# A change to a kernel

A Trainium2 kernel in Tile for eight cores. Each change is traced through the code before it is run; then its result is given, and at the end why.

## The inputs

From the reference program:

~~~python
D_MODEL = 1024
BATCH = 1
SEQ = 512
DEPTH = 1
GRID_W = 64
CTX_LEN = 256
D_INNER = 2 * D_MODEL
HEAD_DIM = 64
N_HEADS = D_INNER // HEAD_DIM
N_GROUPS = 8
HPG = N_HEADS // N_GROUPS
D_STATE = 128
SSM_CONV = 4
SSM_PAD = (2, 1)
CHUNK = 128
D_CONF = D_MODEL
CONF_KERNEL = 31
CONF_PAD = (CONF_KERNEL // 2, CONF_KERNEL // 2)
EPS = 1e-6
GN = N_GROUPS * D_STATE
X_END = D_INNER
B_END = X_END + GN
C_END = B_END + GN
DT_END = C_END + 2 * N_HEADS
Z_END = DT_END + D_INNER
GLU_END = Z_END + 2 * D_CONF
CG_END = GLU_END + D_CONF
IN_COLS = CG_END + 2 * D_MODEL
kernel_name = 'hybrid_ssd_conformer_prefix_block'
_first_inputs = setup_float32
_narrow_inputs = setup_float32
~~~

The reference program's inputs, by name, type and shape, before any split over the cores:

~~~text
x: bfloat16 [1, 512, 1024]
c: bfloat16 [1, 1024]
ctx: bfloat16 [1, 256, 1024]
c_ctx: bfloat16 [1024]
w_mod: bfloat16 [1, 1024, 3072]
b_mod: bfloat16 [1, 3072]
norm_w: bfloat16 [1, 1024]
w_in: bfloat16 [1, 1024, 11328]
ssm_conv_w: bfloat16 [1, 4, 4096]
ssm_conv_b: bfloat16 [1, 4096]
dt_bias: bfloat16 [1, 2, 32]
a_log: bfloat16 [1, 2, 32]
d_skip: bfloat16 [1, 32]
ssm_norm_w: bfloat16 [1, 2048]
w_out_ssm: bfloat16 [1, 2048, 1024]
conf_conv_w: bfloat16 [1, 31, 1024]
conf_conv_b: bfloat16 [1, 1024]
conf_ln_w: bfloat16 [1, 1024]
conf_ln_b: bfloat16 [1, 1024]
w_out_conf: bfloat16 [1, 1024, 1024]
w_out: bfloat16 [1, 1024, 1024]
final_norm_w: bfloat16 [1024]
~~~

## The kernel

This version passes the check below.

~~~python
from contextlib import ExitStack
import concourse.bass as bass
import concourse.tile as tile
from concourse.libnrt import PhysicalAddress, get_dma_mask_from_physical, logical_to_physical_core_id
from concourse import mybir
BF = mybir.dt.bfloat16
F32 = mybir.dt.float32
AF = mybir.ActivationFunctionType
ALU = mybir.AluOpType
SH = ("core_a", "core_b", "hbm")
GROUPS = [list(range(8))]
EPS = 1e-6
def input_shard_spec():
    return {
        "x": (None, SH, None),
        "ctx": (None, SH, None),
        "dt_bias": (None, None, SH),
        "a_log": (None, None, SH),
        "d_skip": (None, SH),
        "ssm_norm_w": (None, SH),
        "conf_conv_w": (None, None, SH),
        "conf_conv_b": (None, SH),
        "conf_ln_w": (None, SH),
        "conf_ln_b": (None, SH),
    }
def kernel(tc, ins, outs):
    nc = tc.nc
    V, S, G, T = nc.vector, nc.scalar, nc.gpsimd, nc.tensor
    out = outs[0]
    NS = mybir.DependencyInfo(mybir.DependencyClass.NoSync, mybir.DependencyReason.DATA)
    SY = mybir.DependencyInfo(mybir.DependencyClass.Sync, mybir.DependencyReason.DATA)
    with ExitStack() as st:
        sb = st.enter_context(tc.sbuf_pool(name="sb", bufs=1))
        wk = st.enter_context(tc.sbuf_pool(name="wk", bufs=2))
        psA = st.enter_context(tc.psum_pool(name="psA", bufs=8))
        st.enter_context(tc.manual_schedule())
        def bank(shape, dt=F32):
            return psA.tile(shape, dt, name="pa", tag="a")
        act_set = S.preload_act_table_set
        act = S.activation
        modall = [sb.tile([128, 8, 2], F32, name=f"modall{j}") for j in range(2)]
        gr = sb.tile([128, 8, 128], BF, name="gr")
        stall = sb.tile([128, 8, 24], F32, name="stall")
        tgA = [sb.tile([128, 8, 64], BF, name=f"tgA{b}") for b in range(2)]
        uA = sb.tile([128, 8, 64], BF, name="uA")
        ynA = [sb.tile([128, 8, 64], BF, name=f"ynA{h}") for h in range(2)]
        fall = [sb.tile([128, 8, 256], BF, name=f"fall{h}") for h in range(2)]
        xcA = sb.tile([128, 8, 256], BF, name="xcA")
        shared = [*modall, gr, stall, *tgA, uA, *ynA, *fall, xcA]
        cc = st.enter_context(tc.collective(replica_groups=GROUPS, shared_outs=[t[:] for t in shared], sems=len(shared) + 5))
        xA = [t[:].rearrange("p r f -> p (r f)").rearrange("p (i r f) -> p i r f", i=2, r=8)[:, i] for t in fall for i in range(2)]
        sems = list(cc.sems)
        ALL = dict(repeat="R p f -> S p R f")
        SCAT = dict(rearrange="R p S f -> S p R f")
        def send(dst, src, mode):
            sem = sems.pop(0)
            cc.remote_dma_broadcast_einops(dst[:], src, remote_sem=sem, **mode)
            cc.wait_inc(sem, 16, acquire=[dst[:]])
        PR = sb.tile([8, 128], BF, name="PR")
        PR2 = sb.tile([40, 128], BF, name="PR2")
        G.dma_start(out=PR2[0:8, :], in_=ins["norm_w"][0].rearrange("(k p) -> k p", p=128))
        xb = sb.tile([96, 1024], BF, name="xb")
        S.dma_start(out=xb[0:64, :], in_=ins["x"][0])
        S.dma_start(out=xb[64:96, :], in_=ins["ctx"][0])
        S.dma_start(out=PR[0:8, :], in_=ins["c"][0].rearrange("(k p) -> k p", p=128))
        act_set("natural_log_exp_and_others")
        psync = nc.sync.partition_id()
        wmv = ins["w_mod"][0].rearrange("(k p) c -> p k c", p=128)
        wmod = sb.tile([128, 8, 256], BF, name="wmod", tag="tM")
        wmg = sb.tile([128, 8, 128], BF, name="wmg")
        nc.sync.dma_start(out=wmod[:], in_=wmv[:, :, bass.ds(psync * 256, 256)])
        nc.sync.dma_start(out=PR2[8:32, :], in_=ins["b_mod"][0].rearrange("(k p) -> k p", p=128))
        nc.sync.dma_start(out=PR2[32:40, :], in_=ins["c_ctx"][:].rearrange("(k p) -> k p", p=128))
        wv = ins["w_in"][0].rearrange("(k p) c -> p k c", p=128)
        wx = sb.tile([128, 8, 256], BF, name="wx", tag="tWX")
        wxv = wv[:, :, bass.ds(psync * 256, 256)]
        nc.sync.dma_start(out=wx[:], in_=wxv)
        def wload(name, base, mul, n):
            w = sb.tile([128, 8, n], BF, name=name, tag="t" + name.upper())
            src = wv[:, :, bass.ds(psync * mul + base, n)] if mul else wv[:, :, base:base + n]
            return w, nc.sync.dma_start(out=w[:], in_=src)
        P2 = sb.tile([64, 128], BF, name="P2")
        nc.sync.dma_start(out=P2[0:31, :], in_=ins["conf_conv_w"][0])
        nc.sync.dma_start(out=P2[31:32, :], in_=ins["conf_conv_b"][:, :])
        nc.sync.dma_start(out=P2[32:33, :], in_=ins["conf_ln_w"][:, :])
        nc.sync.dma_start(out=P2[33:34, :], in_=ins["conf_ln_b"][:, :])
        nc.sync.dma_start(out=P2[34:36, :], in_=ins["ssm_norm_w"][0].rearrange("(k p) -> k p", p=128))
        small = sb.tile([128, 20], BF, name="small")
        nc.sync.dma_start(out=small[:, 0:8], in_=ins["dt_bias"][0].rearrange("a b -> (a b)").partition_broadcast(128))
        nc.sync.dma_start(out=small[:, 8:16], in_=ins["a_log"][0].rearrange("a b -> (a b)").partition_broadcast(128))
        ident = sb.tile([128, 128], BF, name="ident")
        G.memset(ident[:], 0.0)
        G.affine_select(out=ident[:], in_=ident[:], compare_op=ALU.not_equal, fill=1.0, base=0,
                        pattern=[[-1, 128]], channel_multiplier=1)
        CWr = sb.tile([8, 512], BF, name="CWr")
        cw = ins["ssm_conv_w"][0]
        cb = ins["ssm_conv_b"]
        ones = sb.tile([128, 128], BF, name="ones")
        onesf = sb.tile([128, 128], F32, name="onesf")
        eps = sb.tile([128, 1], F32, name="eps")
        V.memset(eps[:], EPS)
        V.memset(ones[:], 1.0)
        V.memset(onesf[:], 1.0)
        inv256 = sb.tile([128, 128], BF, name="inv256")
        V.memset(inv256[:], 1.0 / 256)
        mhalf = sb.tile([128, 8], F32, name="mhalf")
        V.memset(mhalf[:], -0.5)
        RP = sb.tile([128, 2, 4, 776], BF, name="RP", tag="tRP")
        for lo, hi in ((0, 2), (514, 518), (774, 776)):
            V.memset(RP[:, :, :, lo:hi], 0.0)
        pvec = nc.vector.partition_id()
        PC = sb.tile([128, 36], F32, name="PC")
        wcol = sb.tile([128, 4, 8], BF, name="wcol")
        Up = sb.tile([128, 512], BF, name="Up", tag="tUP")
        R = sb.tile([128, 4, 752], BF, name="R", tag="tR")
        Rv = R[:].rearrange("p j (a b) -> p (j a) b", b=94)
        V.memset(Rv[:, :, 0:15], 0.0)
        V.memset(Rv[:, :, 76:94], 0.0)
        V.memset(wcol[96:128, :, 7:8], 0.0)
        def tri(name, dt, cm, step, op):
            m = sb.tile([128, 128], dt, name=name)
            G.affine_select(out=m[:], in_=(onesf if dt == F32 else ones)[:], compare_op=op, fill=0.0, base=0,
                            pattern=[[step, 128]], channel_multiplier=cm)
            return m
        Qf = tri("Qf", BF, -1, 1, ALU.is_ge)
        Qb = tri("Qb", BF, 1, -1, ALU.is_ge)
        Pf = tri("Pf", BF, 1, -1, ALU.is_gt)
        Pb = tri("Pb", BF, -1, 1, ALU.is_gt)
        I4 = sb.tile([128, 32], BF, name="I4")
        G.tensor_tensor(out=I4[:], in0=ident[:, 0:32], in1=ident[:, 32:64], op=ALU.add)
        for q in range(2, 4):
            G.tensor_tensor(out=I4[:], in0=I4[:], in1=ident[:, 32 * q:32 * q + 32], op=ALU.add)
        ppool = nc.gpsimd.partition_id()
        wu = bank([128, 128])
        def warm(n):
            for _ in range(n):
                T.matmul(wu[:], lhsT=ones[:], rhs=ones[:], start=True, stop=True)
        warm(28)
        pr_ps = bank([128, 128], BF)
        T.transpose(pr_ps[:, 0:8], PR[:], ident[0:8, 0:8])
        warm(11)
        md_ps = bank([128, 2, 2])
        mod1 = [sb.tile([128, 2], F32, name=f"mod1_{j}") for j in range(2)]
        ms = sb.tile([96, 2], F32, name="ms")
        rstd = sb.tile([96, 1], F32, name="rstd")
        xn = sb.tile([96, 96], BF, name="xn")
        jk = sb.tile([96, 1024], BF, name="jk", tag="tJK")
        hT = sb.tile([128, 8, 768], BF, name="hT", tag="tH")
        sc = sb.tile([128, 2, 8], BF, name="sc")
        Ax = sb.tile([128, 2, 8], F32, name="Ax")
        Sx = sb.tile([128, 2, 8], F32, name="Sx")
        PRT = sb.tile([128, 40], F32, name="PRT")
        def silu_in(j, src):
            ce = sb.tile([128, 8], F32, name=f"ce{j}")
            act(ce[:], src, AF.Exp, scale=-1.0)
            return ce
        def silu_out(j, ce, src):
            V.tensor_scalar(out=ce[:], in0=ce[:], scalar1=1.0, scalar2=None, op0=ALU.add)
            V.reciprocal(ce[:], ce[:])
            V.tensor_tensor(out=sc[:, j, :], in0=ce[:], in1=src, op=ALU.mult)
        def mod_mm(j):
            for b in range(2):
                for k in range(8):
                    T.matmul(md_ps[:, b, j:j + 1], lhsT=wmod[:, k, 128 * b:128 * b + 128], rhs=sc[:, j, k:k + 1],
                             start=(k == 0), stop=(k == 7))
        act(jk[:, 0:496], xb[:, 0:496], AF.Square, scale=1.0 / 32, accum_out=ms[:, 0:1])
        V.scalar_tensor_tensor(out=jk[:, 496:1024], in0=xb[:, 496:1024], scalar=1.0 / 1024, in1=xb[:, 496:1024],
                               op0=ALU.mult, op1=ALU.mult, accum_out=ms[:, 1:2])
        V.tensor_scalar(out=ms[:, 1:2], in0=ms[:, 1:2], scalar1=EPS, scalar2=None, op0=ALU.add)
        c0 = silu_in(0, pr_ps[:, 0:8])
        silu_out(0, c0, pr_ps[:, 0:8])
        act(rstd[:], ms[:, 0:1], AF.Ln, bias=ms[:, 1:2])
        act(rstd[:], rstd[:], AF.Exp, scale=-0.5)
        V.tensor_scalar(out=xn[:], in0=ident[0:96, 0:96], scalar1=rstd[:], scalar2=None, op0=ALU.mult)
        xps = [bank([128, 4, 96]) for _ in range(2)]
        xs = [sb.tile([128, n, 64], BF, name=f"xs{n}") for n in (1, 3, 4)]
        xc = sb.tile([128, 8, 32], BF, name="xc")
        def x_turn(lo, hi):
            for k in range(lo, hi):
                T.matmul(xps[k // 4][:, k % 4, :], lhsT=xb[:, 128 * k:128 * k + 128], rhs=xn[:], start=True, stop=True)
        x_turn(0, 4)
        S.copy(xs[0][:], xps[0][:, 0:1, 0:64])
        S.copy(xs[1][:], xps[0][:, 1:4, 0:64])
        mod_mm(0)
        V.tensor_copy(mod1[0][:], md_ps[:, :, 0])
        x_turn(4, 8)
        S.copy(xs[2][:], xps[1][:, :, 0:64])
        T.transpose(pr_ps[:, 16:56], PR2[:], ident[0:40, 0:40])
        V.tensor_copy(PRT[:], pr_ps[:, 16:56])
        c1 = silu_in(1, PRT[:, 32:40])
        act(c1[:], c1[:], AF.Ln, bias=1.0)
        act(c1[:], c1[:], AF.Exp, scale=-1.0)
        V.tensor_scalar(out=PRT[:, 16:24], in0=PRT[:, 16:24], scalar1=1.0, scalar2=None, op0=ALU.add)
        for k, n, i, o in ((0, 1, 0, 0), (1, 1, 1, 0), (2, 2, 1, 1), (4, 2, 2, 0), (6, 2, 2, 2)):
            send(xA[k // 2][:, :, 64 * (k % 2):64 * (k % 2) + 64 * n], xs[i][:, o:o + n].rearrange("p k t -> p (k t)"), ALL)
            if k == 0:
                send(modall[0], mod1[0][:], ALL)
        G.dma_start(out=CWr[0:4, 0:256], in_=cw[:, bass.ds(ppool * 256, 256)])
        G.dma_start(out=CWr[4:5, 0:256], in_=cb[:, bass.ds(ppool * 256, 256)])
        for lo, src in ((0, cw), (4, cb)):
            n = src.shape[0]
            G.dma_start(out=CWr[lo:lo + n, 256:512].rearrange("t (j c) -> t j c", j=2),
                        in_=src[:, 2048:4096].rearrange("t (j c) -> t j c", j=2)[:, :, bass.ds(ppool * 128, 128)])
        def mod_coef(j):
            V.tensor_tensor(out=Ax[:, j, :], in0=modall[j][:, 4:8, :], in1=PRT[:, 16:24], op=ALU.add)
            V.tensor_tensor(out=Sx[:, j, :], in0=modall[j][:, 0:4, :], in1=PRT[:, 8:16], op=ALU.add)
            return V.tensor_tensor(out=Ax[:, j, :], in0=Ax[:, j, :], in1=PRT[:, 0:8], op=ALU.mult)
        def modulate(j, k, eng):
            if j == 0:
                dst = hT[:, k, 0:512].rearrange("p (r t) -> p r t", t=64)
                src = xA[k // 2].rearrange("p r (k t) -> p k r t", t=64)[:, k % 2]
            else:
                dst = hT[:, k, 512:768].rearrange("p (r t) -> p r t", t=32)
                src = xcA[:].rearrange("p r (k t) -> p k r t", t=32)[:, k]
            if eng == 0:
                return act(dst, src, AF.Identity, bias=Sx[:, j, k:k + 1], scale=Ax[:, j, k:k + 1])
            else:
                return V.tensor_scalar(out=dst, in0=src, scalar1=Ax[:, j, k:k + 1], scalar2=Sx[:, j, k:k + 1],
                                op0=ALU.mult, op1=ALU.add)
        i_coef = mod_coef(0)
        V.tensor_tensor(out=sc[:, 1, :], in0=c1[:], in1=PRT[:, 32:40], op=ALU.mult)
        warm(21)
        mod_mm(1)
        px = [bank([128, 512]) for _ in range(2)]
        for k in range(8):
            i_mod = modulate(0, k, k % 4 != 3)
            for b in range(2):
                T.matmul(px[b][:], lhsT=wx[:, k, 128 * b:128 * b + 128], rhs=hT[:, k, 0:512], start=(k == 0), stop=(k == 7))
            if k == 1:
                V.tensor_copy(mod1[1][:], md_ps[:, :, 1])
                send(modall[1], mod1[1][:], ALL)
            if k == 7:
                p2_ps = bank([128, 64], BF)
                T.transpose(p2_ps[:, 0:36], P2[0:36, :], ident[0:36, 0:36])
                S.copy(PC[:], p2_ps[:, 0:36])
            if k == 3:
                V.tensor_copy(xc[:, 0:4], xps[0][:, :, 64:96])
                S.copy(xc[:, 4:8], xps[1][:, :, 64:96])
                send(xcA, xc[:].rearrange("p k t -> p (k t)"), ALL)
        I2 = sb.tile([128, 64], BF, name="I2")
        G.tensor_tensor(out=I2[:], in0=ident[:, 0:64], in1=ident[:, 64:128], op=ALU.add)
        M4 = sb.tile([128, 128], F32, name="M4")
        G.tensor_copy(M4[:].rearrange("p (a b) -> p a b", b=32), I4[:].unsqueeze(1).broadcast_to([128, 4, 32]))
        wq = [sb.tile([128, 2, 8, 128], BF, name=f"wq{i}", tag=f"tQ{i}") for i in range(2)]
        wgb, wga, wB, wC = (wq[i][:, j] for i in range(2) for j in range(2))
        def qload(w, base):
            gated.append(nc.sync.dma_start(out=w, in_=wv[:, :, bass.ds(psync * 128 + base, 128)]))
        wdt, i_wdt = wload("wdt", 4096, 0, 64)
        gated = [i_wdt]
        qload(wgb, 7232)
        qload(wga, 6208)
        for g in gated:
            tc.add_manual_dep(g.ins, i_coef.ins.name, SY, reason="weights behind the first exchanges")
        gated = []
        qload(wB, 2048)
        qload(wC, 3072)
        for g in gated:
            tc.add_manual_dep(g.ins, i_mod.ins.name, SY, reason="weights behind the first exchanges")
        G.dma_start(out=small[:, 16:20], in_=ins["d_skip"][0].partition_broadcast(128))
        bmr = sb.tile([128, 128], BF, name="bmr")
        G.dma_start(out=bmr[:], in_=ins["b_mod"][0][bass.ds(ppool * 128 + 2048, 128)].partition_broadcast(128))
        scb = sb.tile([128, 8, 32], BF, name="scb")
        G.tensor_copy(scb[:], sc[:, 0, :].unsqueeze(2).broadcast_to([128, 8, 32]))
        for q in range(4):
            n = 8 if q < 3 else 7
            for j in range(4):
                G.tensor_copy(wcol[32 * q:32 * q + 32, j, 0:n], PC[32 * j:32 * j + 32, q:31:4])
        WD = sb.tile([128, 32, 32], BF, name="WD")
        G.tensor_tensor(out=WD[:], in0=wcol[:].rearrange("p j m -> p (j m)").unsqueeze(2).broadcast_to([128, 32, 32]),
                        in1=I4[:].unsqueeze(1).broadcast_to([128, 32, 32]), op=ALU.mult)
        def half(ap, h):
            return ap.rearrange("p (s h t) -> p h s t", h=2, t=32)[:, h]
        wdo = sb.tile([128, 8, 32], BF, name="wdo")
        V.memset(wdo[:], 0.0)
        V.tensor_copy(wdo[:, :, 0:8].rearrange("p k (d r) -> p k d r", d=2),
                      wdt[:].rearrange("p k (d h) -> p k d h", d=2)[:, :, :, bass.ds(pvec * 4, 4)])
        mod_coef(1)
        dth = sb.tile([128, 2, 768], BF, name="dth", tag="tDG")
        def dt_part(lo, n):
            p = bank([128, n])
            for i in range(2):
                for q in range(4):
                    T.matmul(p[32 * q:32 * q + 32, :], lhsT=wdo[:, 4 * i + q, :], rhs=hT[:, 4 * i + q, lo:lo + n],
                             start=(i == 0), stop=(i == 1), skip_group_check=True)
            S.copy(dth[:, 0, lo:lo + n], p[:])
            V.tensor_tensor(out=dth[:, 1, lo:lo + n], in0=p[:], in1=dth[:, 0, lo:lo + n], op=ALU.subtract)
        def dt_mm(c):
            for i in range(2):
                T.matmul(dt_ps[:, c, :], lhsT=dth[:, i, 128 * c:128 * c + 128], rhs=I4[:, 0:8], start=(i == 0), stop=(i == 1))
        def pack(b0, b1, lo, hi):
            for u in range(2):
                p0, q0 = 64 * u, 64 - 64 * u
                V.tensor_copy(RP[q0:q0 + 64, u, b0:b1, lo:hi - 1], RP[p0:p0 + 64, u, b0:b1, lo + 1:hi])
        def fill(b, lo, p, halves=(0, 1), both=False):
            n = p.shape[-1]
            if 0 in halves:
                S.copy(RP[0:64, 0, b, lo:lo + n], p[0:64, :])
            if 1 in halves:
                (S.copy if both else V.tensor_copy)(RP[64:128, 1, b, lo:lo + n], p[64:128, :])
        def proj(w, col, tok0, n):
            p = bank([128, n])
            for k in range(8):
                T.matmul(p[:], lhsT=w[:, k, col:col + 128], rhs=hT[:, k, tok0:tok0 + n], start=(k == 0), stop=(k == 7))
            return p
        dts = sb.tile([128, 6, 8], F32, name="dts")
        da = sb.tile([128, 6, 8], F32, name="da")
        dtr = sb.tile([128, 6, 8], F32, name="dtr")
        sp = sb.tile([128, 6, 8], F32, name="sp")
        aneg = sb.tile([128, 8], F32, name="aneg")
        def dt_chain(lo, n):
            r = dtr[:, lo:lo + n, :]
            s_ = sp[:, lo:lo + n, :]
            V.tensor_tensor(out=r.rearrange("p c (d r) -> p c d r", d=2),
                            in0=dt_ps[:, lo:lo + n, :].rearrange("p c (d r) -> p c d r", d=2),
                            in1=small[:, 0:8].rearrange("p (d r) -> p d r", d=2).unsqueeze(1).broadcast_to([128, n, 2, 4]), op=ALU.add)
            act(s_, r, AF.Abs)
            act(s_, s_, AF.Exp, scale=-1.0)
            act(s_, s_, AF.Ln, bias=1.0)
        def dt_finish(lo, n):
            r = dtr[:, lo:lo + n, :]
            s_ = sp[:, lo:lo + n, :]
            V.scalar_tensor_tensor(out=dts[:, lo:lo + n, :], in0=r, scalar=0.0, in1=s_, op0=ALU.max, op1=ALU.add)
            V.scalar_tensor_tensor(out=da[:, lo:lo + n, :], in0=dts[:, lo:lo + n, :], scalar=-1.0,
                                   in1=aneg[:].unsqueeze(1).broadcast_to([128, n, 8]), op0=ALU.mult, op1=ALU.mult)
        QD = sb.tile([128, 4, 2, 4, 128], BF, name="QD", tag="tGm")
        def qd(c, d):
            for r in range(4):
                if d == 0:
                    V.tensor_scalar(out=QD[:, c, 0, r, :], in0=Qf[:], scalar1=da[:, c, r:r + 1], scalar2=None, op0=ALU.mult)
                else:
                    G.tensor_scalar(out=QD[:, c, 1, r, :], in0=Qb[:], scalar1=da[:, c, 4 + r:5 + r], scalar2=1.0, op0=ALU.mult, op1=ALU.mult)
        dt_part(0, 512)
        act(aneg[:], small[:, 8:16], AF.Exp)
        for b in range(2):
            fill(b, 2, px[b], (0,))
        pb = proj(wgb, 0, 0, 512)
        dt_ps = bank([128, 6, 8])
        for c in range(4):
            dt_mm(c)
        wcg, _ = wload("wcg", 8256, 128, 128)
        nc.sync.dma_start(out=wmg[:], in_=wmv[:, :, bass.ds(psync * 128 + 2048, 128)])
        dt_chain(0, 4)
        for k in range(4):
            modulate(1, k, 1)
        dt_finish(0, 4)
        for c in range(4):
            qd(c, 1)
        da2 = sb.tile([128, 2, 6, 8], BF, name="da2")
        qd(0, 0)
        sg_ = sb.tile([128, 512], F32, name="sg_", tag="tSG")
        qd(1, 0)
        act(sg_[:], pb[:], AF.Abs)
        act(sg_[:], sg_[:], AF.Exp, scale=-1.0)
        act(sg_[:], sg_[:], AF.Ln, bias=1.0)
        V.scalar_tensor_tensor(out=sg_[:], in0=pb[:], scalar=0.0, in1=sg_[:], op0=ALU.min, op1=ALU.subtract)
        modulate(1, 4, 0)
        modulate(1, 5, 0)
        act(sg_[:], sg_[:], AF.Exp)
        modulate(1, 6, 0)
        modulate(1, 7, 0)
        qd(2, 0)
        pa = proj(wga, 0, 0, 512)
        V.tensor_tensor(out=Up[:], in0=pa[:], in1=sg_[:], op=ALU.mult)
        qd(3, 0)
        def taps(j):
            for q in range(4):
                V.tensor_copy(Rv[32 * q:32 * q + 32, 8 * j:8 * j + 8, 15 - q:79 - q],
                              Up[32 * j:32 * j + 32, :].rearrange("p (a b) -> p a b", b=64))
        woc = sb.tile([128, 8, 1024], BF, name="woc")
        wocv = ins["w_out_conf"][0].rearrange("(k p) c -> p k c", p=128)
        nc.sync.dma_start(out=woc[:, 0], in_=wocv[:, 0])
        wz, _ = wload("wz", 4160, 256, 256)
        wgt, _ = wload("wgt", 9280, 256, 256)
        E = sb.tile([128, 4, 512], BF, name="E", tag="tM")
        def seg(c):
            sg = bank([128, 512])
            T.matmul(sg[:], lhsT=Pf[:], rhs=QD[:, c, 0].rearrange("p r l -> p (r l)"), start=True, stop=False)
            T.matmul(sg[:], lhsT=Pb[:], rhs=QD[:, c, 1].rearrange("p r l -> p (r l)"), start=False, stop=True)
            act(E[:, c, :], sg[:], AF.Exp)
        p = proj(wB, 0, 0, 512)
        fill(2, 2, p)
        taps(0)
        p = proj(wC, 0, 0, 512)
        fill(3, 2, p)
        dt_part(512, 256)
        seg(0)
        CWT = sb.tile([128, 4, 5], F32, name="CWT")
        cw_ps = bank([128, 4, 16], BF)
        for b in range(4):
            T.transpose(cw_ps[:, b, 0:5], CWr[0:5, 128 * b:128 * b + 128], ident[0:5, 0:5])
        S.copy(CWT[:], cw_ps[:, :, 0:5])
        dgc = sb.tile([128, 2, 4, 2, 64], BF, name="dgc", tag="tDG")
        CWP = sb.tile([128, 2, 4, 2], F32, name="CWP")
        G.tensor_copy(CWP[0:64, 0], CWT[0:64, :, 0:4:2])
        G.tensor_copy(CWP[64:128, 0], CWT[0:64, :, 1:4:2])
        G.tensor_copy(CWP[0:64, 1], CWT[64:128, :, 1:4:2])
        G.tensor_copy(CWP[64:128, 1], CWT[64:128, :, 0:4:2])
        for b in (2, 3, 0, 1):
            for u in range(2):
                for j in range(2):
                    G.tensor_scalar(out=dgc[:, u, b, j, :], in0=I2[:], scalar1=CWP[:, u, b, j:j + 1], scalar2=1.0, op0=ALU.mult, op1=ALU.mult)
        G.tensor_scalar(out=bmr[:], in0=bmr[:], scalar1=0.5, scalar2=1.0, op0=ALU.mult, op1=ALU.mult)
        dskc = sb.tile([128, 2], F32, name="dskc")
        for h in range(2):
            G.tensor_copy(dskc[64 * h:64 * h + 64, :], small[64 * h:64 * h + 64, 16 + h:20:2])
        dgs = sb.tile([128, 2, 128], BF, name="dgs")
        for b in range(2):
            G.tensor_scalar(out=dgs[:, b, :], in0=ident[:], scalar1=dskc[:, b:b + 1], scalar2=1.0, op0=ALU.mult, op1=ALU.mult)
        for b in range(2):
            fill(b, 2, px[b], (1,), True)
        taps(1)
        p0 = proj(wx, 0, 512, 256)
        for c in range(4, 6):
            dt_mm(c)
        dt_chain(4, 2)
        seg(1)
        taps(2)
        dt_finish(4, 2)
        V.tensor_copy(da2[:, 0], da[:])
        V.tensor_tensor(out=da2[:, 1], in0=da[:], in1=da2[:, 0], op=ALU.subtract)
        nc.sync.dma_start(out=woc[:, 1], in_=wocv[:, 1])
        p1 = proj(wx, 128, 512, 256)
        gq = bank([128, 128])
        for i in range(2):
            for q in range(4):
                T.matmul(gq[32 * q:32 * q + 32, :], lhsT=scb[:, 4 * i + q, :], rhs=wmg[:, 4 * i + q, :],
                         start=(i == 0), stop=(i == 1), skip_group_check=True)
        gpf = sb.tile([128, 2, 128], BF, name="gpf")
        S.copy(gpf[:, 0], gq[:])
        taps(3)
        V.tensor_tensor(out=gpf[:, 1], in0=gq[:], in1=gpf[:, 0], op=ALU.subtract)
        seg(2)
        cs = bank([128, 2, 6, 8])
        for dst, m, lo, hi in ((cs[:, 0], ones, 0, 8), (cs[:, 1, :, 0:4], Qf, 0, 4), (cs[:, 1, :, 4:8], Qb, 4, 8)):
            for i in range(2):
                T.matmul(dst, lhsT=m[:], rhs=da2[:, i, :, lo:hi], start=(i == 0), stop=(i == 1))
        dec = sb.tile([128, 2, 6, 8], F32, name="dec")
        act(dec[:].rearrange("p x a b -> p (x a b)"), cs[:].rearrange("p x a b -> p (x a b)"), AF.Exp)
        csb = sb.tile([128, 2, 6, 8], F32, name="csb")
        V.tensor_copy(csb[:], cs[:])
        we = sb.tile([128, 6, 8], F32, name="we")
        V.tensor_tensor(out=we[:], in0=csb[:, 0], in1=csb[:, 1], op=ALU.subtract)
        V.tensor_tensor(out=we[:, 4, 0:4], in0=we[:, 4, 0:4], in1=csb[:, 0, 5, 0:4], op=ALU.add)
        V.tensor_tensor(out=we[:, 5, 4:8], in0=we[:, 5, 4:8], in1=csb[:, 0, 4, 4:8], op=ALU.add)
        fill(0, 518, p0, both=True)
        act(we[:].rearrange("p a b -> p (a b)"), we[:].rearrange("p a b -> p (a b)"), AF.Exp)
        V.tensor_tensor(out=we[:], in0=we[:], in1=dts[:], op=ALU.mult)
        p_ctx = proj(wB, 0, 512, 256)
        seg(3)
        wo = sb.tile([128, 8, 1024], BF, name="wo")
        wov = ins["w_out"][0].rearrange("(k p) c -> p k c", p=128)
        wosv = ins["w_out_ssm"][0].rearrange("(k p) c -> p k c", p=128)
        for k in (2, 4, 6):
            nc.sync.dma_start(out=woc[:, k:k + 2], in_=wocv[:, k:k + 2])
        pack(2, 4, 0, 516)
        act_set("silu_and_others")
        fill(1, 518, p1, both=True)
        cf = bank([128, 8, 64])
        for m in range(8):
            for j in range(4):
                T.matmul(cf[32 * j:32 * j + 32], lhsT=WD[:, 8 * j + m, :],
                         rhs=R[:, j, :].rearrange("p (a b) -> p a b", b=94)[:, :, 4 * m:4 * m + 64],
                         start=(m == 0), stop=(m == 7), skip_group_check=True)
        uc = sb.tile([128, 512], BF, name="uc")
        act(uc[:], cf[:].rearrange("p a b -> p (a b)"), AF.Identity, bias=PC[:, 31:32])
        fill(2, 518, p_ctx, both=True)
        pack(0, 3, 516, 776)
        pack(0, 2, 0, 516)
        gp = bank([128, 128])
        for i in range(2):
            T.matmul(gp[:], lhsT=ones[:], rhs=gpf[:, i], start=(i == 0), stop=(i == 1))
        grow = sb.tile([128, 128], BF, name="grow")
        V.scalar_tensor_tensor(out=grow[:], in0=gp[:], scalar=0.5 / 32, in1=bmr[:], op0=ALU.mult, op1=ALU.add)
        send(gr, grow[:], ALL)
        xsT = sb.tile([128, 4, 768], BF, name="xsT")
        def conv(b, col, tok0, n):
            cv = bank([128, n])
            for j in range(2):
                for u, r_ in enumerate((RP[:, 0], RP[:, 1])):
                    T.matmul(cv[64 * u:64 * u + 64, :], lhsT=dgc[:, u, b, j, :], rhs=r_[:, b, col + 2 * j:col + 2 * j + n],
                             start=(j == 0), stop=(j == 1), skip_group_check=True)
            return act(xsT[:, b, tok0:tok0 + n], cv[:], AF.Silu, bias=CWT[:, b, 4:5])
        conv(2, 0, 0, 512)
        conv(3, 0, 0, 512)
        ut = bank([128, 4, 128], BF)
        st6 = sb.tile([128, 4, 6], F32, name="st6")
        for i in range(4):
            T.transpose(ut[:, i, :], uc[:, 128 * i:128 * i + 128], ident[:])
        for i in range(4):
            i_st6 = V.bn_stats(st6[:, i, :], ut[:, i, :])
        send(stall, st6[:].rearrange("p a b -> p (a b)"), ALL)
        flight = []
        def paced(g):
            if len(flight) >= 4:
                tc.add_manual_dep(g.ins, flight[-4].ins.name, SY, reason="paced load")
            flight.append(g)
        for k in range(8):
            paced(nc.sync.dma_start(out=wo[:, k], in_=wov[:, k]))
        fnw = sb.tile([128, 256], BF, name="fnw")
        for q in range(4):
            nc.sync.dma_start(out=fnw[32 * q:32 * q + 32, :], in_=ins["final_norm_w"][256 * q:256 * q + 256].partition_broadcast(32))
        wos = []
        for name, n in (("tN", 6), ("tR", 3), ("tQ0", 1), ("tRP", 6)):
            t = sb.tile([128, n, 1024], BF, name="wos" + name, tag=name)
            wos += [t[:, i] for i in range(n)]
        conv(2, 516, 512, 256)
        for b in range(2):
            conv(b, 516, 512, 256)
        for b in range(2):
            conv(b, 0, 0, 512)
        for k in range(16):
            paced(nc.sync.dma_start(out=wos[k], in_=wosv[:, k]))
        xtk = sb.tile([128, 6, 256], BF, name="xtk")
        Btk = sb.tile([128, 6, 128], BF, name="Btk")
        SM = sb.tile([128, 2, 4, 128], BF, name="SM")
        sz = sb.tile([128, 2, 512], BF, name="sz")
        xw = sb.tile([128, 2, 6, 256], BF, name="xw")
        xd = sb.tile([128, 2, 4, 256], BF, name="xd", tag="tWX")
        hst = sb.tile([128, 2, 4, 256], BF, name="hst")
        Gm = sb.tile([128, 2, 4, 512], BF, name="Gm", tag="tGm")
        def mk_xw(d, c, n=1):
            V.tensor_tensor(out=xw[:, d, c:c + n].rearrange("p c (r q) -> p c r q", q=64),
                            in0=xtk[:, c:c + n].rearrange("p c (r q) -> p c r q", q=64),
                            in1=we[:, c:c + n, 4 * d:4 * d + 4].unsqueeze(3).broadcast_to([128, n, 4, 64]), op=ALU.mult)
        un = sb.tile([128, 4, 128], BF, name="un")
        ub = bank([128, 4, 128], BF)
        bt_ps = bank([128, 6, 128], BF)
        for c in range(6):
            T.transpose(bt_ps[:, c, :], xsT[:, 2, 128 * c:128 * c + 128], ident[:])
        S.copy(Btk[:], bt_ps[:])
        tpc = bank([128, 2, 256], BF)
        for c in range(2):
            for b in range(2):
                T.transpose(tpc[:, c, 128 * b:128 * b + 128], xsT[:, b, 512 + 128 * c:640 + 128 * c], ident[:])
        V.tensor_copy(xtk[:, 4:6, :], tpc[:])
        sT = bank([128, 4, 128])
        for c in range(4):
            T.matmul(sT[:, c, :], lhsT=xsT[:, 2, 128 * c:128 * c + 128], rhs=xsT[:, 3, 128 * c:128 * c + 128], start=True, stop=True)
        for d in range(2):
            mk_xw(d, 4, 2)
        sTc = sb.tile([128, 4, 128], BF, name="sTc")
        S.copy(sTc[:], sT[:])
        tpx = bank([128, 4, 256], BF)
        for b in range(2):
            for c in range(4):
                T.transpose(tpx[:, c, 128 * b:128 * b + 128], xsT[:, b, 128 * c:128 * c + 128], ident[:])
        S.copy(xtk[:, 0:4, :], tpx[:])
        for d in range(2):
            V.tensor_tensor(out=SM[:, d], in0=sTc[:], in1=(Qf, Qb)[d][:].unsqueeze(1).broadcast_to([128, 4, 128]), op=ALU.mult)
        for d in range(2):
            mk_xw(d, (0, 3)[d])
        for d in range(2):
            mk_xw(d, 1, 2)
        def mk_xd(d):
            G.tensor_tensor(out=xd[:, d].rearrange("p c (r q) -> p c r q", q=64),
                            in0=xtk[:, 0:4].rearrange("p c (r q) -> p c r q", q=64),
                            in1=dts[:, 0:4, 4 * d:4 * d + 4].unsqueeze(3).broadcast_to([128, 4, 4, 64]), op=ALU.mult)
        mk_xd(0)
        mvr = sb.tile([128, 4, 2], F32, name="mvr")
        st2 = sb.tile([128, 4, 48], F32, name="st2")
        V.tensor_copy(st2[:].rearrange("p i (r s) -> p i r s", s=6), stall[:].rearrange("p r (i s) -> p i r s", s=6))
        for i in range(4):
            V.bn_aggr(mvr[:, i, :], st2[:, i, :])
        lr = sb.tile([128, 4], F32, name="lr")
        V.tensor_scalar(out=lr[:], in0=mvr[:, :, 1], scalar1=EPS, scalar2=None, op0=ALU.add)
        G.tensor_tensor(out=lr[:], in0=lr[:], in1=mhalf[:, 0:4], op=ALU.pow)
        mk_xd(1)
        p = proj(wz, 0, 0, 512)
        act(sz[:, 0, :], p[:], AF.Silu)
        for d in range(2):
            hp = bank([128, 256])
            T.matmul(hp[:], lhsT=Btk[:, 4, :], rhs=xw[:, d, 4, :], start=True, stop=False)
            T.matmul(hp[:], lhsT=Btk[:, 5, :], rhs=xw[:, d, 5, :], start=False, stop=True)
            S.copy(hst[:, d, (0, 3)[d], :], hp[:])
        def step_mm(n):
            kps = bank([128, 2, 256])
            for d in range(2):
                c = (n, 3 - n)[d]
                T.matmul(kps[:, d, :], lhsT=Btk[:, c, :], rhs=xw[:, d, c, :], start=True, stop=True)
            return kps
        def step_dve(n, kps):
            hm = wk.tile([128, 2, 256], F32, name="hm")
            for d in range(2):
                c = (n, 3 - n)[d]
                V.tensor_tensor(out=hm[:, d].rearrange("p (r q) -> p r q", q=64), in0=hst[:, d, c].rearrange("p (r q) -> p r q", q=64),
                                in1=dec[:, 0, c, 4 * d:4 * d + 4].unsqueeze(2).broadcast_to([128, 4, 64]), op=ALU.mult)
            for d in range(2):
                c = (n, 3 - n)[d]
                nx = (c + 1, c - 1)[d]
                V.tensor_tensor(out=hst[:, d, nx, :], in0=hm[:, d], in1=kps[:, d, :], op=ALU.add)
        nb = sb.tile([128, 4], F32, name="nb")
        k0 = step_mm(0)
        step_dve(0, k0)
        V.scalar_tensor_tensor(out=nb[:], in0=mvr[:, :, 0], scalar=-1.0, in1=lr[:], op0=ALU.mult, op1=ALU.mult)
        p = proj(wz, 128, 0, 512)
        act(sz[:, 1, :], p[:], AF.Silu)
        k1 = step_mm(1)
        k2 = step_mm(2)
        step_dve(1, k1)
        step_dve(2, k2)
        scg = sb.tile([128, 512], BF, name="scg")
        p = proj(wcg, 0, 0, 512)
        act(scg[:], p[:], AF.Silu)
        for i in range(4):
            act(un[:, i, :], ut[:, i, :], AF.Identity, bias=nb[:, i:i + 1], scale=lr[:, i:i + 1])
        def mk_G(c):
            for d in range(2):
                (G if c >= 2 else V).tensor_tensor(out=Gm[:, d, c].rearrange("p (r l) -> p r l", r=4), in0=E[:, c].rearrange("p (r l) -> p r l", r=4),
                                in1=SM[:, d, c, :].unsqueeze(1).broadcast_to([128, 4, 128]), op=ALU.mult)
        def scale_wo(eng, k):
            eng.tensor_tensor(out=wo[:, k, :], in0=wo[:, k, :], in1=gr[:].rearrange("p a b -> p (a b)"), op=ALU.mult)
        yo = sb.tile([128, 4, 256], BF, name="yo")
        yt = sb.tile([128, 4, 512], BF, name="yt", tag="tQ1")
        def yadd(c):
            V.tensor_tensor(out=yo[:, c], in0=yt[:, c, 0:256], in1=yt[:, c, 256:512], op=ALU.add)
        def yoff(c):
            p = bank([128, 512])
            for d in range(2):
                T.matmul(p[:, 256 * d:256 * d + 256], lhsT=xsT[:, 3, 128 * c:128 * c + 128], rhs=hst[:, d, c, :], start=True, stop=True)
            V.tensor_tensor(out=yt[:, c].rearrange("p (a q) -> p a q", q=64), in0=p[:].rearrange("p (a q) -> p a q", q=64),
                            in1=dec[:, 1, c, :].unsqueeze(2).broadcast_to([128, 8, 64]), op=ALU.mult)
            if c:
                yadd(c - 1)
        for c in (2, 3, 0, 1):
            mk_G(c)
        tg = sb.tile([128, 2, 512], BF, name="tg")
        def gate(b):
            p = proj(wgt, 128 * b, 0, 512)
            act(tg[:, b, :], p[:], AF.Tanh, scale=0.5)
            send(tgA[b], tg[:, b, :].rearrange("p (s f) -> p s f", s=8), SCAT)
        gate(0)
        scale_wo(G, 5)
        for i in range(4):
            T.transpose(ub[:, i, :], un[:, i, :], ident[:])
        us = sb.tile([128, 512], BF, name="us")
        act(us[:], ub[:].rearrange("p a b -> p (a b)"), AF.Silu, bias=PC[:, 33:34], scale=PC[:, 32:33])
        for c in range(4):
            yoff(c)
        yadd(3)
        uf = sb.tile([128, 512], BF, name="uf")
        V.tensor_tensor(out=uf[:], in0=us[:], in1=scg[:], op=ALU.mult)
        send(uA, uf[:].rearrange("p (s f) -> p s f", s=8), SCAT)
        gate(1)
        for k in (6, 7):
            scale_wo(G, k)
        act_set("natural_log_exp_and_others")
        def ydiag(y, b):
            for c in range(4):
                for d in range(2):
                    for rr in range(2):
                        r = 2 * b + rr
                        T.matmul(y[64 * rr:64 * rr + 64, 128 * c:128 * c + 128], lhsT=xd[:, d, c, 64 * r:64 * r + 64],
                                 rhs=Gm[:, d, c, 128 * r:128 * r + 128], start=(c == 0 and d == 0), stop=False, skip_group_check=True)
        ys = [bank([128, 512]) for _ in range(2)]
        for b in range(2):
            ydiag(ys[b], b)
        yg = sb.tile([128, 2, 2, 256], BF, name="yg", tag="tXN")
        sq = sb.tile([128, 2, 2, 256], BF, name="sq", tag="tSG")
        gl = sb.tile([128, 2, 256], F32, name="gl", tag="tJK")
        grs = sb.tile([128, 2, 256], BF, name="grs")
        ygw = sb.tile([128, 2, 2, 256], BF, name="ygw", tag="tWCG")
        ynS = [sb.tile([128, 8, 2, 32], BF, name=f"ynS{h}") for h in range(2)]
        def yend(h):
            for b in range(2):
                for c in range(4):
                    T.matmul(half(ys[b][:, 128 * c:128 * c + 128], h), lhsT=yo[:, c, 128 * b:128 * b + 128],
                             rhs=half(ident[:], h), start=False, stop=False, skip_group_check=True)
                T.matmul(half(ys[b][:], h), lhsT=dgs[:, b, :], rhs=half(xsT[:, b, 0:512], h), start=False, stop=True, skip_group_check=True)
                V.tensor_tensor(out=yg[:, b, h].rearrange("p (s t) -> p s t", t=32), in0=half(ys[b][:], h), in1=half(sz[:, b], h), op=ALU.mult)
                if b == 1:
                    V.tensor_tensor(out=sq[:, b, h], in0=yg[:, b, h], in1=yg[:, b, h], op=ALU.mult)
                elif h == 0:
                    act(sq[:, b, h], yg[:, b, h], AF.Square)
        def yweight(h):
            for b in range(2):
                V.tensor_scalar(out=ygw[:, b, h], in0=yg[:, b, h], scalar1=PC[:, 34 + b:35 + b], scalar2=None, op0=ALU.mult)
        def gnorm(h):
            gm = bank([128, 256])
            for b in range(2):
                T.matmul(gm[:], lhsT=inv256[:], rhs=sq[:, b, h], start=(b == 0), stop=(b == 1))
            act(gl[:, h], gm[:], AF.Ln, bias=eps[:])
            act(grs[:, h], gl[:, h], AF.Exp, scale=-0.5)
            V.tensor_tensor(out=ynS[h][:].rearrange("p s b t -> p b s t"), in0=ygw[:, :, h].rearrange("p b (s t) -> p b s t", t=32),
                            in1=grs[:, h].rearrange("p (s t) -> p s t", t=32).unsqueeze(1).broadcast_to([128, 2, 8, 32]), op=ALU.mult)
            send(ynA[h], ynS[h][:].rearrange("p s b t -> p s (b t)"), SCAT)
        def own_mm(p, lhs, rhs, first, last):
            for q in range(4):
                T.matmul(p[32 * q:32 * q + 32, :], lhsT=lhs, rhs=rhs[:, 256 * q:256 * q + 256],
                         start=first, stop=last, skip_group_check=True)
        br = sb.tile([128, 2, 2, 256], BF, name="br", tag="tUP")
        def conf_out(h):
            p = bank([128, 256])
            for r in range(8):
                own_mm(p, uA[:, r, 32 * h:32 * h + 32], woc[:, r, :], r == 0, r == 7)
            S.copy(br[:, 0, h], p[:])
        so = [None, None]
        def ssm_mm(h, lo, hi):
            if lo == 0:
                so[h] = bank([128, 256])
            for r in range(lo, hi):
                for b in range(2):
                    own_mm(so[h], ynA[h][:, r, 32 * b:32 * b + 32], wos[2 * r + b], r == 0 and b == 0, r == 7 and b == 1)
        def ssm_copy(h):
            S.copy(br[:, 1, h], so[h][:])
        m2 = sb.tile([128, 2, 2, 4, 32], BF, name="m2")
        mg = sb.tile([128, 2, 2, 4, 32], BF, name="mg")
        bt = {}
        def back_mm(a, h):
            bt[a, h] = [bank([128, 4, 32], BF) for _ in range(2)]
            for j in range(2):
                T.transpose(bt[a, h][j][:].rearrange("p a b -> p (a b)"), br[:, a, h, 128 * j:128 * j + 128], ident[:])
        def back_dve(a, h):
            for j in range(2):
                dst = (m2, mg)[a][:, h, j]
                g = tgA[j][:, 4 * (1 - a):4 * (1 - a) + 4, 32 * h:32 * h + 32]
                V.scalar_tensor_tensor(out=dst, in0=g, scalar=1.0, in1=bt[a, h][j][:], op0=ALU.add, op1=ALU.mult)
            if a:
                V.tensor_tensor(out=mg[:, h, h:], in0=mg[:, h, h:], in1=m2[:, h, h:], op=ALU.add)
        ops = [bank([128, 256]) for _ in range(2)]
        def wout_pre(h):
            for q in range(4):
                T.matmul(ops[h][32 * q:32 * q + 32, :], lhsT=ident[32 * h:32 * h + 32, 32 * h:32 * h + 32], rhs=xb[32 * h:32 * h + 32, 256 * q:256 * q + 256],
                         start=True, stop=False, skip_group_check=True)
        def wout(h, src=mg, js=(0, 1), qs=range(4)):
            for j in js:
                for q in qs:
                    own_mm(ops[h], src[:, h, j, q, :], wo[:, 2 * q + j, :], False, src is mg and j == 1 and q == 3)
        fo = sb.tile([128, 2, 256], BF, name="fo")
        fs = sb.tile([128, 2], F32, name="fs")
        opw = sb.tile([128, 2, 256], F32, name="opw", tag="tJK")
        fr = sb.tile([128, 2], F32, name="fr")
        def final_sum(h):
            jj = wk.tile([128, 256], BF, name="jj")
            act(jj[:], ops[h][:], AF.Square, scale=1.0 / 32, accum_out=fs[:, h:h + 1])
        def weigh(h):
            V.tensor_tensor(out=opw[:, h], in0=ops[h][:], in1=fnw[:], op=ALU.mult)
        def final(h):
            ft = bank([128, 1])
            T.matmul(ft[:], lhsT=M4[:], rhs=fs[:, h:h + 1], start=True, stop=True)
            act(fr[:, h:h + 1], ft[:], AF.Ln, bias=eps[:])
            act(fr[:, h:h + 1], fr[:, h:h + 1], AF.Exp, scale=-0.5)
            V.tensor_scalar(out=fo[:, h], in0=opw[:, h], scalar1=fr[:, h:h + 1], scalar2=None, op0=ALU.mult)
        def store(h):
            dst = out[0].rearrange("(r h t) c -> h t r c", h=2, t=32)[h]
            for q in range(4):
                (nc.sync, (nc.sync, nc.scalar)[h])[q % 2].dma_start(out=dst[:, :, 256 * q:256 * q + 256], in_=fall[h][32 * q:32 * q + 32, :, :])
        yend(0)
        yweight(0)
        wout_pre(0)
        wout_pre(1)
        yend(1)
        gnorm(0)
        yweight(1)
        act(sq[:, 0, 1], yg[:, 0, 1], AF.Square)
        conf_out(0)
        conf_out(1)
        for k in range(3):
            scale_wo(V, k)
        gnorm(1)
        back_mm(0, 0)
        back_dve(0, 0)
        scale_wo(V, 3)
        scale_wo(V, 4)
        ssm_mm(0, 0, 8)
        ssm_copy(0)
        back_mm(0, 1)
        ssm_mm(1, 0, 3)
        back_mm(1, 0)
        back_dve(1, 0)
        back_dve(0, 1)
        ssm_mm(1, 3, 8)
        ssm_copy(1)
        wout(0, mg, (0,))
        back_mm(1, 1)
        wout(0, mg, (1,))
        final_sum(0)
        back_dve(1, 1)
        weigh(0)
        wout(1, m2, (0,))
        wout(1, mg, (0,), (0, 1))
        final(0)
        wout(1, mg, (0,), (2, 3))
        wout(1, mg, (1,))
        final_sum(1)
        weigh(1)
        final(1)
        last = [sems.pop(0) for _ in range(2)]
        for arm in tc.SwitchCoreId([mybir.EngineType.Pool], n=128):
            first = arm.logical - arm.logical % 8
            cores = [logical_to_physical_core_id(first + r, arm.node_id_4, trn_type="TRN2") for r in range(8)]
            to = PhysicalAddress.from_phys(cores[0])
            masks = [get_dma_mask_from_physical(c, cores[0]) for c in cores]
            rank = arm.logical % 8
            for h in range(2):
                cc.remote_dma(fall[h][:, rank, :], fo[:, h], remote_sem=last[h], pid=to.pnc, routing_id=to.rid, dma_engine_mask=masks[rank])
                if rank == 0:
                    cc.wait_inc(last[h], sum(m.bit_count() for m in masks), acquire=[fall[h][:]])
        store(0)
        store(1)
~~~

## The check

Each version is built for the chip and then run in the instruction-level simulator with its race detector on. The run must end, and the outputs must be finite and agree with the reference within bounds. A version can fail by a data race, a semaphore race, a deadlock, NaN or inf, wrong values, a read of memory that it has not written, or a refusal by the build. The simulator fills memory that was never written with NaN and refuses most reads of bytes that still belong to an earlier tile. Tile gives a tile its slot at its first write; tiles of one tag take their slots in the order in which the code first writes them, while other ready work may be reordered; a deadlock over slots is found when the kernel is built.

## Change 1, to the kernel above

~~~diff
--- before.py
+++ after.py
@@ -400,12 +400,6 @@
                 for j in range(2):
                     G.tensor_scalar(out=dgc[:, u, b, j, :], in0=I2[:], scalar1=CWP[:, u, b, j:j + 1], scalar2=1.0, op0=ALU.mult, op1=ALU.mult)
         G.tensor_scalar(out=bmr[:], in0=bmr[:], scalar1=0.5, scalar2=1.0, op0=ALU.mult, op1=ALU.mult)
-        dskc = sb.tile([128, 2], F32, name="dskc")
-        for h in range(2):
-            G.tensor_copy(dskc[64 * h:64 * h + 64, :], small[64 * h:64 * h + 64, 16 + h:20:2])
-        dgs = sb.tile([128, 2, 128], BF, name="dgs")
-        for b in range(2):
-            G.tensor_scalar(out=dgs[:, b, :], in0=ident[:], scalar1=dskc[:, b:b + 1], scalar2=1.0, op0=ALU.mult, op1=ALU.mult)
         for b in range(2):
             fill(b, 2, px[b], (1,), True)
         taps(1)
@@ -436,6 +430,8 @@
                 T.matmul(dst, lhsT=m[:], rhs=da2[:, i, :, lo:hi], start=(i == 0), stop=(i == 1))
         dec = sb.tile([128, 2, 6, 8], F32, name="dec")
         act(dec[:].rearrange("p x a b -> p (x a b)"), cs[:].rearrange("p x a b -> p (x a b)"), AF.Exp)
+        dcb = sb.tile([128, 4, 8], BF, name="dcb")
+        G.tensor_copy(dcb[:], dec[:, 1, 0:4, :])
         csb = sb.tile([128, 2, 6, 8], F32, name="csb")
         V.tensor_copy(csb[:], cs[:])
         we = sb.tile([128, 6, 8], F32, name="we")
@@ -556,6 +552,9 @@
                             in0=xtk[:, 0:4].rearrange("p c (r q) -> p c r q", q=64),
                             in1=dts[:, 0:4, 4 * d:4 * d + 4].unsqueeze(3).broadcast_to([128, 4, 4, 64]), op=ALU.mult)
         mk_xd(0)
+        xdk = sb.tile([128, 4, 256], BF, name="xdk", tag="tDG")
+        G.tensor_tensor(out=xdk[:].rearrange("p c (r q) -> p c r q", q=64), in0=xtk[:, 0:4].rearrange("p c (r q) -> p c r q", q=64),
+                        in1=small[:, 16:20].unsqueeze(1).unsqueeze(3).broadcast_to([128, 4, 4, 64]), op=ALU.mult)
         mvr = sb.tile([128, 4, 2], F32, name="mvr")
         st2 = sb.tile([128, 4, 48], F32, name="st2")
         V.tensor_copy(st2[:].rearrange("p i (r s) -> p i r s", s=6), stall[:].rearrange("p r (i s) -> p i r s", s=6))
@@ -611,16 +610,22 @@
             eng.tensor_tensor(out=wo[:, k, :], in0=wo[:, k, :], in1=gr[:].rearrange("p a b -> p (a b)"), op=ALU.mult)
         yo = sb.tile([128, 4, 256], BF, name="yo")
         yt = sb.tile([128, 4, 512], BF, name="yt", tag="tQ1")
+        yp = sb.tile([128, 4, 512], BF, name="yp", tag="tWZ")
         def yadd(c):
             V.tensor_tensor(out=yo[:, c], in0=yt[:, c, 0:256], in1=yt[:, c, 256:512], op=ALU.add)
+        def yskip(c):
+            V.tensor_tensor(out=yo[:, c], in0=yo[:, c], in1=xdk[:, c], op=ALU.add)
         def yoff(c):
             p = bank([128, 512])
             for d in range(2):
                 T.matmul(p[:, 256 * d:256 * d + 256], lhsT=xsT[:, 3, 128 * c:128 * c + 128], rhs=hst[:, d, c, :], start=True, stop=True)
-            V.tensor_tensor(out=yt[:, c].rearrange("p (a q) -> p a q", q=64), in0=p[:].rearrange("p (a q) -> p a q", q=64),
-                            in1=dec[:, 1, c, :].unsqueeze(2).broadcast_to([128, 8, 64]), op=ALU.mult)
+            S.copy(yp[:, c], p[:])
+            V.tensor_tensor(out=yt[:, c].rearrange("p (a q) -> p a q", q=64), in0=yp[:, c].rearrange("p (a q) -> p a q", q=64),
+                            in1=dcb[:, c, :].unsqueeze(2).broadcast_to([128, 8, 64]), op=ALU.mult)
             if c:
                 yadd(c - 1)
+            if c > 1:
+                yskip(c - 2)
         for c in (2, 3, 0, 1):
             mk_G(c)
         tg = sb.tile([128, 2, 512], BF, name="tg")
@@ -632,11 +637,13 @@
         scale_wo(G, 5)
         for i in range(4):
             T.transpose(ub[:, i, :], un[:, i, :], ident[:])
-        us = sb.tile([128, 512], BF, name="us")
-        act(us[:], ub[:].rearrange("p a b -> p (a b)"), AF.Silu, bias=PC[:, 33:34], scale=PC[:, 32:33])
         for c in range(4):
             yoff(c)
         yadd(3)
+        yskip(2)
+        yskip(3)
+        us = sb.tile([128, 512], BF, name="us")
+        act(us[:], ub[:].rearrange("p a b -> p (a b)"), AF.Silu, bias=PC[:, 33:34], scale=PC[:, 32:33])
         uf = sb.tile([128, 512], BF, name="uf")
         V.tensor_tensor(out=uf[:], in0=us[:], in1=scg[:], op=ALU.mult)
         send(uA, uf[:].rearrange("p (s f) -> p s f", s=8), SCAT)
@@ -664,8 +671,7 @@
             for b in range(2):
                 for c in range(4):
                     T.matmul(half(ys[b][:, 128 * c:128 * c + 128], h), lhsT=yo[:, c, 128 * b:128 * b + 128],
-                             rhs=half(ident[:], h), start=False, stop=False, skip_group_check=True)
-                T.matmul(half(ys[b][:], h), lhsT=dgs[:, b, :], rhs=half(xsT[:, b, 0:512], h), start=False, stop=True, skip_group_check=True)
+                             rhs=half(ident[:], h), start=False, stop=True, skip_group_check=True)
                 V.tensor_tensor(out=yg[:, b, h].rearrange("p (s t) -> p s t", t=32), in0=half(ys[b][:], h), in1=half(sz[:, b], h), op=ALU.mult)
                 if b == 1:
                     V.tensor_tensor(out=sq[:, b, h], in0=yg[:, b, h], in1=yg[:, b, h], op=ALU.mult)
~~~

### Trace

1. The hunks in order.
 a. `dskc` and `dgs` go: two untagged tiles and four Pool instructions.
 b. `dcb` [128,4,8] BF is added, a Pool copy of `dec[:, 1, 0:4, :]`.
 c. `xdk` [128,4,256] BF in tag `tDG` is added, a Pool multiply of `xtk[:, 0:4]` by `small[:, 16:20]`.
 d. `yp` [128,4,512] BF in tag `tWZ` is added, with `yskip`; `yoff` copies its bank by ScalarE into `yp`, then multiplies `yp` by `dcb` on VectorE.
 e. `us` moves behind the four `yoff` calls; `yskip(2)` and `yskip(3)` follow `yadd(3)`.
 f. `yend` loses the `dgs` matmul, and its `yo` matmuls now carry `stop=True`.
 No semaphore, `send` or collective list is touched.

2. Removed names. Does anything still read `dgs` or `dskc`? The only reader of `dgs` was the matmul `lhsT=dgs[:, b, :]` in `yend`, which goes in hunk f, and `dskc` was read only to build `dgs`. No reader is left. The removed Pool instructions carried no explicit wait. Closed.

3. Does the replacement compute the same term? Before, `dskc` partition 64h+i, column b held `small` column 16+h+2b, so channel 128b+64h+i got head 2b+h. The matmul added `dskc[m,b] * xsT[m, b, tok]`. Now `xtk[:, c, 128b+m]` is the transpose of `xsT[:, b, 128c:128c+128]`. The view `(r q)` with q=64 gives r=(128b+m)//64, which is 2b+h. The operand `small[:, 16:20].unsqueeze(1).unsqueeze(3)` is [128,1,4,1], broadcast to [128,4,4,64], so it indexes r. The head is the same. In `yend`, `lhsT=yo[:, c, 128*b:128*b+128]` has tokens on the contraction side and `half(ident[:], h)` picks the token columns, so the added term arrives transposed at [channel, token], once for each h. Closed as the same sum.

4. Is each chunk skipped in exactly once, and after its `yadd`? Trips of `yoff`:
 - c=0: neither call.
 - c=1: `yadd(0)`.
 - c=2: `yadd(1)`, then `yskip(0)`; `yo[:,0]` was written in trip 1.
 - c=3: `yadd(2)`, then `yskip(1)`.
 - after the loop: `yadd(3)`, `yskip(2)`, `yskip(3)`.
 Each of 0 to 3 occurs once, behind its `yadd`. A read of `yo` right after a write on VectorE still needs a semaphore, as the Trainium skill's VectorE page warns, but `yo` is a tile and its accesses are tracked, so Tile emits that wait. `yskip` has `out` and `in0` identical, not partly overlapping. Closed.

5. Slot `tDG`. Its tenants are `dth` (2*768*2 = 3072 B), `dgc` (2*4*2*64*2 = 2048 B) and `xdk` (4*256*2 = 2048 B), so the slot stays at 3072 B. The first write of `xdk` needs `dgc` released. The readers of `dgc` are the `conv` matmuls; the last are `conv(b, 0, 0, 512)` for b=0,1, which are written before the `wosv` loads, and `mk_xd(0)` comes later still. No reader of `dgc` follows `xdk`. Could Pool's wait close a cycle? Those matmuls need `RP`, `dgc` and banks, all produced earlier in the code, and `xtk`, which `xdk` also needs, is itself a transpose of the `conv` results. No cycle.

6. Slot `tWZ`. `wload` forms its tag as `"t" + name.upper()`, so `wz` is in `tWZ` with 8*256*2 = 4096 B. `yp` is 4*512*2 = 4096 B. The readers of `wz` are `proj(wz, 0, 0, 512)` and `proj(wz, 128, 0, 512)`, both before `scg` and thus before the first `S.copy(yp[:, c], p[:])`. No other tile takes that tag; `ygw` is in `tWCG` and `xd` in `tWX`. Closed.

7. `dcb` on Pool. `act(dec...)` writes `dec` before it, and its operands are SBUF, so Pool's lack of PSUM access is not involved. Could Pool wait here on something that waits on Pool? `dec` needs `cs`, `cs` needs `da2`, `da2` needs `da` after `dt_finish(4, 2)`, and this needs `dt_mm(4)` and `dt_mm(5)`. These read `dth`, whose slot `dgc` takes over. The Pool writes of `dgc` therefore wait for those matmuls, and the matmuls do not wait for `dgc`. Pool passes `dgc`, `bmr`, then `dcb`. Later Pool work, the `gr` exchange included, comes after `dcb` in the code. Closed.

8. Operands of `yoff`. Bank columns are 256d+64r+q, so view `(a q)` gives a=4d+r; `dcb[:, c, :]` has eight values in the order d*4+r. The broadcast [128,8,1] to [128,8,64] matches. ScalarE reads PSUM and writes BF to SBUF, so the PSUM narrow-write rule does not apply. VectorE's two SBUF inputs both start at partition 0, so the quadrant hang cannot arise.

9. Banks with `us` moved. `ub` takes its slot at the transposes before `yoff` and now keeps it until `us`. At that point `ut` has been read by `un`, `ys` and `ops` are first written later, and `gate(0)`'s bank frees after its Tanh. Live at most: `ub` and four `yoff` banks, with any late `gate` bank, below eight. Even if slots went round in turn, the order `ub`, four, `gate(1)`, `ys` twice, then `ops[0]` puts the reuse of `ub` behind `us`. ScalarE's order is `tg` 0, four copies, `us`, `tg` 1; each copy needs only `xsT` and `hst`, made earlier. No cycle.

10. Activation set. `us` (Silu) still precedes `act_set("natural_log_exp_and_others")`, and plain copies are in every set by the Trainium skill's ScalarE page. Closed.

11. `yend` flags. `ydiag` opens with start at c=0, d=0 for each 64-partition half; later writes accumulate. In `yend(0)` the matmul for c covers columns 128c+64s+t, s in 0..1, t in 0..31. Four of them cover the 256 columns that the removed matmul stopped. VectorE reads just these. `yend(1)` continues on the other half with `start=False`. By the Trainium skill's PSUM page `last_mm` has no effect, so bits stay set and sums go on accumulating. `skip_group_check=True` stays. The matmul in `yend` reads `yo` after `yskip`, a tracked tile.

12. Precision. `yp`, `dcb`, `xdk` and the second sum in `yo` each add one BF rounding, about 2^-9 relative. The path already rounds `yt`, `yo` and `hst` to BF, and `d_skip` was BF in `small` and in `dgs`. `dec` is an exponential of decays, at most about 1, so nothing overflows. The bounds themselves are left out, so a small risk remains.

13. Space falls: 8+512 B removed untagged, 64 B added. `small[:, 16:20]` is written by the Pool-issued DMA of `d_skip` before `xdk`, and Tile tracks it.

14. Weighing. The riskiest new access is the first write of `xdk` over `dgc`; `conv(b, 0, 0, 512)` being the last reader, ahead in the code, closes it. The `yp` reuse closes with `proj(wz, 128, 0, 512)`. No ordering, space or value fault was found; only the extra BF roundings leave doubt. The forecast is a pass.

Verdict before the run: it passes the check (chance of passing: 91 in 100).

### Result

The version passed the check.

## Why change 1 passed

A near version deadlocked:

~~~text
concourse.bass_interp.DeadlockException: Deadlock detected!
Tile xdk_906 (needed by I-907, InstTensorTensor from kernel.py::556) is waiting for a slot of tag 'tR' of pool 'sb' (bufs=1); all of that tag's slots are held by wostR_807.
If the tiles on a line above must be live at the same time, raise bufs= for their tag or give some of them another tag.
Core 0, ins I-917, InstTensorTensor from kernel.py::565 deadlocked waiting for instruction I-907, InstTensorTensor from kernel.py::556 to start in instruction I-917
Core 0, ins I-918, InstTensorTensor from kernel.py::551 deadlocked waiting for instruction I-917, InstTensorTensor from kernel.py::565 to start in instruction I-918
[cut]
~~~

From that version to this one:

~~~diff
--- before.py
+++ after.py
@@ -553,5 +553,5 @@
                             in1=dts[:, 0:4, 4 * d:4 * d + 4].unsqueeze(3).broadcast_to([128, 4, 4, 64]), op=ALU.mult)
         mk_xd(0)
-        xdk = sb.tile([128, 4, 256], BF, name="xdk", tag="tR")
+        xdk = sb.tile([128, 4, 256], BF, name="xdk", tag="tDG")
         G.tensor_tensor(out=xdk[:].rearrange("p c (r q) -> p c r q", q=64), in0=xtk[:, 0:4].rearrange("p c (r q) -> p c r q", q=64),
                         in1=small[:, 16:20].unsqueeze(1).unsqueeze(3).broadcast_to([128, 4, 4, 64]), op=ALU.mult)
@@ -611,5 +611,5 @@
         yo = sb.tile([128, 4, 256], BF, name="yo")
         yt = sb.tile([128, 4, 512], BF, name="yt", tag="tQ1")
-        yp = sb.tile([128, 4, 512], BF, name="yp", tag="tQ0")
+        yp = sb.tile([128, 4, 512], BF, name="yp", tag="tWZ")
         def yadd(c):
             V.tensor_tensor(out=yo[:, c], in0=yt[:, c, 0:256], in1=yt[:, c, 256:512], op=ALU.add)
~~~

The place most likely to break was the choice of slot for the two new tiles. The deciding rule is in the check's text: tiles of one tag are first written in code order, so in a tag with one slot (bufs=1) a new tile waits until the earlier tenant's last reader is done.

In the near version `xdk` shared `tR` with `wostR`, which the `wosv` loads fill earlier. The readers of `wostR` are the `own_mm` calls in `ssm_mm`. They need `ynA`, which comes by `gnorm`, `yg` and `yo` from `yskip`, which reads `xdk`. So `xdk` waited on its own consumer. The message names exactly this: `xdk_906` waits for `tR`, held by `wostR_807`. I-917 and I-918 are caught behind it.

Here `xdk` follows `dgc` in `tDG`. The last readers of `dgc` are the `conv(b, 0, 0, 512)` matmuls, which are inputs of `xtk` and stand before `xdk`.

The other differing line moved `yp` from `tQ0`, where `wostQ0` (`wos[9]`, also read only in `ssm_mm`) sat ahead. That would likely close the same cycle; not run alone. In `tWZ` the readers of `wz` are two `proj` calls before `yoff`.

On a chip. No chip run of this version is shown, and a pass in the simulator leaves that open.

The trace in hindsight. Steps 5 and 6 decided it: they name each slot's earlier tenant and its last reader, and show that neither depends on the new tile. No step's conclusion is false. Step 11's "later writes accumulate" is loose: the start at c=0, d=0 clears the bits of the whole bank in its quadrants, so the first matmul onto the columns of c=1 to 3 overwrites, and only the ones after it add; the sum is the same. Recounted: `dth` 3072 B, `dgc` and `xdk` 2048 B each, `wz` and `yp` 4096 B each; `ops[0]` is the ninth bank first written counting from `ub`. Step 12 rested on bounds that are left out; the pass settles that the extra bfloat16 roundings stay inside them for the test's inputs. Step 9's slots going round in turn was a supposition, and the pass shows no bank cycle was found. The trace named no fault.

To carry over. When a new tile is put into an existing tag with one slot (bufs=1), find the tag's tenant written just before it and check that none of that tenant's readers depends, through any chain, on the new tile.
